# A change to a kernel

A Trainium2 kernel in raw Bass. Each change is traced through the code before it is run; then its result is given, and at the end why.

## The inputs

From the reference program:

~~~python
D_MODEL = 1024
BATCH = 1
SEQ = 256
DEPTH = 1
N_MIXERS = 2
N_ATTN_LAYERS = (DEPTH + N_MIXERS - 1) // N_MIXERS
N_FOURIER_LAYERS = DEPTH // N_MIXERS
N_DIFF_HEADS = 8
DIFF_HEAD_DIM = D_MODEL // N_DIFF_HEADS // 2
DIFF_V_DIM = 2 * DIFF_HEAD_DIM
Q_BLOCK = 128
N_FOURIER_GROUPS = 4
FOURIER_GROUP_DIM = D_MODEL // N_FOURIER_GROUPS
N_EXPERT_GROUPS = 4
EXPERTS_PER_GROUP = 4
N_EXPERTS = N_EXPERT_GROUPS * EXPERTS_PER_GROUP
EXPERT_TOP_K = 2
D_EXPERT = D_MODEL // 2
N_ADA = 6
ADA_INIT_SCALE = 0.5
EPS = 1e-6
N_ATTN_HEADS = 8
ATTN_HEAD_DIM = 64
KV_LATENT = 256
N_IDX_HEADS = 8
IDX_HEAD_DIM = 32
TOPK_MAX = 256
N_RWKV_HEADS = 8
RWKV_HEAD_DIM = 64
DECAY_LORA = 64
AAA_LORA = 64
GATE_LORA = 160
N_GROUPS = 4
EXPERTS_PER_GROUP_2 = 8
N_EXPERTS_2 = N_GROUPS * EXPERTS_PER_GROUP_2
D_EXPERT_2 = 512
TOP_K_EXPERTS = 2
NORM_EPS = 1e-6
GN_EPS = 64e-5
ATTN_W = N_ATTN_HEADS * ATTN_HEAD_DIM
RWKV_W = N_RWKV_HEADS * RWKV_HEAD_DIM
IDX_Q_W = N_IDX_HEADS * IDX_HEAD_DIM
def setup_inputs(seed=0):
    out = dict(first_inputs(seed))
    for name, value in second_inputs(seed + 1).items():
        if name != "x":
            out[name + "_2"] = value
    return out
def setup_inputs(seed=0):
    import zlib
    import numpy as np
    out = dict(_drawn_inputs(seed))
    spreads = {}
    factors = {'norm_mix': 6.666,
     'norm_ffn': 4.158,
     'attn_lam_q1': 3.155,
     'attn_lam_k1': 102.712,
     'attn_lam_q2': 6.639,
     'attn_lam_k2': 8.0,
     'attn_subln': 4.716,
     'router_group_b': 8.0,
     'router_expert_b': 7.964,
     'mix_norm_g_2': 4.313,
     'kv_norm_g_2': 28.621,
     'q_norm_g_2': 30.375,
     'k_norm_g_2': 32.938,
     'rwkv_w2_2': 5.41,
     'rwkv_a0_2': 7.459,
     'rwkv_k_k_2': 200.0,
     'rwkv_k_a_2': 8.0,
     'rwkv_ln_w_2': 200.0,
     'rwkv_ln_b_2': 197.439,
     'moe_norm_g_2': 14.388,
     'router_expert_bias_2': 32.474,
     'rwkv_w0_2': 2.686}
    for name, (base, spread) in spreads.items():
        noise = np.random.default_rng([zlib.crc32(name.encode()), seed]).standard_normal(out[name].shape)
        drawn = base * np.exp(spread * noise) if base else spread * noise
        out[name] = __import__('jax').numpy.asarray(drawn.astype(out[name].dtype))
    for name, factor in factors.items():
        out[name] = (out[name] * factor).astype(out[name].dtype)
    return out
~~~

## The kernel

This version passes the check below. Parts that the changes do not touch are left out, as marked.

~~~python
import math
from contextlib import ExitStack
import numpy as np
import concourse.bass as bass
from concourse import mybir
F32 = mybir.dt.float32
I32 = mybir.dt.int32
ALU = mybir.AluOpType
ACT = mybir.ActivationFunctionType
X = mybir.AxisListType.X
P = 128
S = 256
D = 1024
NT = S // P
KC = D // P
EPS = 1e-6
CELL = 4096
# ... lines 18 to 32 left out
def build(nc, inp, out, debug=None, until=99):
    ctx = ExitStack()
    with ctx:
# ... lines 36 to 38 left out
        def sem(name):
            if name not in sems:
                sems[name] = nc.alloc_semaphore(name)
            return sems[name]
# ... lines 43 to 49 stand in the diff
            nc.all_engine_barrier()
        def chain(eng, name):
            count = [0]
            def step(ins):
# ... lines 54 to 57 left out
        v_step = chain(nc.vector, "v_chain")
        p_step = chain(nc.gpsimd, "p_chain")
        ring = sb("ring", 6 * CELL)
        side = sb("side", 2 * CELL)
        acc = sb("acc", 6 * D)
        tmp = sb("tmp", CELL)
# ... lines 64 to 69 left out
        before = sb("before", P)
# ... lines 71 to 84 left out
        ps = [ctx.enter_context(nc.psum_tensor(f"ps{i}", [P, 512], F32)) for i in range(8)]
        x3 = x_sb[:, :].rearrange("p (t d) -> p t d", t=NT)
        xn3 = xn_sb[:, :].rearrange("p (t d) -> p t d", t=NT)
        hT = hT_sb[:, :].rearrange("p (c s) -> p c s", c=KC)
        g_b = gate_rows[:, :].rearrange("p (g d) -> p g d", g=2)
        def cell(i, kc=8, w=512):
            return ring[:, i * CELL:i * CELL + kc * w].rearrange("p (c n) -> p c n", c=kc)
        def w_cols(ap, a, b):
            return ap[:, a:b].rearrange("(c p) n -> p c n", p=P)
# ... lines 94 to 111 left out
        def load_ada(sp, w, first, n, base):
            for i in range(first, first + n):
# ... lines 114 to 116 left out
                sp.dma_start(side_slot(g), w_cols(w, i * AW, (i + 1) * AW)).then_inc(
# ... lines 118 to 133 left out
        def ada_columns(pe, vecs, bank, name, wait):
            pe.wait_ge(sem(wait[0]), wait[1])
            for n, m in enumerate(vecs):
# ... lines 137 to 155 left out
        def rms_vector(v, n, out3, weight=None, name="xn_ready"):
# ... lines 157 to 161 left out
            for t in range(NT):
                if weight is None:
# ... lines 164 to 177 left out
        def hT_vector(v, n):
            v.wait_ge(sem("mod_done"), n + 1)
            for c in range(KC):
# ... lines 181 to 183 left out
                v.tensor_scalar(hT[:, c, :], ps[4 + c // 2][:, o:o + S], modc[:, (2 * (n % 2)) * KC + c:(2 * (n % 2)) * KC + c + 1],
                                modc[:, (2 * (n % 2) + 1) * KC + c:(2 * (n % 2) + 1) * KC + c + 1],
                                ALU.mult, ALU.add).then_inc(sem("hT_done"), 1)
        with nc.Block() as block:
            @block.sync
            def _(sp):
                sp.dma_start(x3, inp["x"][0].rearrange("(t p) d -> p t d", p=P)).then_inc(sem("x_loaded"), 16)
                sp.wait_ge(sem("rows_zero"), 1)
                for rows, st, spec in ((rowsA, stA, ROWS_A), (rowsB, stB, ROWS_B)):
                    for name, n in spec:
                        src = inp[name]
# ... lines 195 to 197 left out
                for i, name in enumerate(("q_norm_g_2", "k_norm_g_2")):
                    for h in range(2):
                        sp.dma_start(rowsB[nB + i:nB + i + 1, h * 64:(h + 1) * 64], inp[name]).then_inc(
                            sem("rows_loaded"), 16)
                mu = inp["rwkv_mu_2"].rearrange("a n -> (a n)")
# ... lines 203 to 206 left out
                load_ada(sp, inp["ada_w"][0], 0, 8, 0)
                for i in range(6):
                    sp.dma_start(cell(i), w_cols(inp["attn_w_in"][0], i * 512, (i + 1) * 512)).then_inc(
                        sem(f"m1_loaded{i}"), 16)
                for i, name in enumerate(("attn_lam_q1", "attn_lam_k1", "attn_lam_q2", "attn_lam_k2")):
                    sp.dma_start(lam_in[:, i, :], inp[name][0:1, :].broadcast_to((P, 64))).then_inc(
                        sem("lam_loaded"), 16)
                for i, m in enumerate((2, 5)):
                    sp.dma_start(g_b[:, i, :], inp["ada_b"][0:1, m * D:(m + 1) * D].broadcast_to((P, D))).then_inc(
# ... lines 216 to 218 left out
            def _(pool):
                pool.memset(tmp[:, 0:2 * P], 0.0).then_inc(sem("rows_zero"), 1)
                pool.wait_ge(sem("rows_zero"), 1)
                p_step(pool.memset(ident[:, :], 0.0))
                p_step(pool.memset(ones[:, :], 1.0))
                p_step(pool.memset(headones[:, :], 1.0))
                p_step(pool.affine_select(out=ident[:, :], in_=ident[:, :], compare_op=ALU.not_equal, fill=1.0, base=0,
                                          pattern=[[-1, P]], channel_multiplier=1))
                p_step(pool.affine_select(out=before[:, :], in_=ones[:, :], compare_op=ALU.is_gt, fill=0.0, base=0,
                                          pattern=[[1, P]], channel_multiplier=-1))
                p_step(pool.memset(headones[0:64, 64:128], 0.0))
                p_step(pool.memset(headones[64:128, 0:64], 0.0))
                pool.iota(slot_ids[:, :], pattern=[[1, SLOTS]], base=0, channel_multiplier=0,
                          allow_small_or_imprecise_dtypes=True).then_inc(sem("const"), 1)
            @block.tensor
            def _(pe):
                pe.wait_ge(sem("const"), 1)
                pe.wait_ge(sem("rows_loaded"), 16 * N_ROW_DMAS)
                pe.transpose(ps[0][:, 0:P], rowsA, ident[:, :])
                pe.transpose(ps[0][:, P:2 * P], rowsB, ident[:, :]).then_inc(sem("cols_psum"), 1)
                ada_columns(pe, (0, 1), 1, "modc_psum", ("ada_used", 8))
                hT_tensor(pe, 0)
            @block.scalar
            def _(act):
                act.wait_ge(sem("x_loaded"), 16)
                rms_scalar(act, 0, xn_sb)
                act.wait_ge(sem("cols_done"), 2)
                act.activation(cond[:, :], colsA[:, 0:16], ACT.Sigmoid).then_inc(sem("sig_c"), 1)
            @block.vector
            def _(v):
                v.wait_ge(sem("cols_psum"), 1)
                v.tensor_copy(colsA[:, :], ps[0][:, 0:P]).then_inc(sem("cols_done"), 1)
                v.tensor_copy(colsB[:, :], ps[0][:, P:2 * P]).then_inc(sem("cols_done"), 1)
                rms_vector(v, 0, xn3)
                v.wait_ge(sem("sig_c"), 1)
                v_step(v.tensor_tensor(cond[:, :], cond[:, :], colsA[:, 0:16], ALU.mult))
                sum_ada(v, 0, 8, 0, 0)
# ... lines 256 to 271 left out
        with nc.Block() as block:
            @block.sync
            def _(sp):
                load_ada(sp, inp["ada_w"][0], 8, 16, 0)
            @block.tensor
            def _(pe):
                for m in range(16):
# ... lines 279 to 284 left out
                    w = cell(m // 4)
# ... lines 286 to 303 left out
            def _(act):
                act.wait_ge(sem("lam_sums"), 1)
                act.activation(lam[:, 2:4], lam[:, 0:2], ACT.Exp).then_inc(sem("lam_exp"), 1)
                for m in range(16):
                    act.wait_ge(sem("qk_psum"), m + 1)
                    act.activation(qkT[:, m, :], ps[m % 4][:, 0:S], ACT.Copy).then_inc(sem("qk_out"), 1)
                for g in range(4):
                    t, n = g // 2, g % 2
                    act.wait_ge(sem("v_psum"), g + 1)
                    act.activation(v3[:, t, n * 512:(n + 1) * 512], ps[4 + g][:, :], ACT.Copy).then_inc(sem("v_out"), 1)
# ... lines 314 to 341 left out
        with nc.Block() as block:
            @block.sync
            def _(sp):
                for i in range(2):
                    sp.dma_start(cell(4 + i), w_cols(inp["attn_w_out"][0], i * 512, (i + 1) * 512)).then_inc(
                        sem(f"wo1_loaded{i}"), 16)
            @block.gpsimd
            def _(pool):
                pool.iota(dist, pattern=[[P, NT], [-1, S]], base=0, channel_multiplier=1,
                          allow_small_or_imprecise_dtypes=True).then_inc(sem("dist"), 1)
# ... lines 352 to 386 left out
            def _(act):
                for u in range(U + 1):
                    if u < U:
                        act.wait_ge(sem("att_max"), u + 1)
                        for w in range(2):
                            act.activation(e_a[:, u % 2, w * S:(w + 1) * S], sS[:, u % 2, w * S:(w + 1) * S], ACT.Exp,
                                           bias=st_a[:, 4 * u + w:4 * u + w + 1], scale=0.125,
                                           accum_out=st_a[:, 4 * u + 2 + w:4 * u + 3 + w]).then_inc(sem("att_exp"), 1)
                    if u >= 1:
                        act.wait_ge(sem("att_aT_psum"), u)
                        act.activation(aT[:, (u - 1) % 2, :], ps[4 + (u - 1) % 2][:, 0:S], ACT.Copy).then_inc(sem("att_aT"), 1)
# ... lines 398 to 458 left out
            def _(sp):
                load_router(sp, 0, inp["router_group_w"][0], inp["router_expert_w"][0].rearrange("d g e -> d (g e)"),
                            inp["router_group_b"], inp["router_expert_b"].rearrange("a g e -> a (g e)"))
# ... lines 462 to 481 left out
            def _(act):
                for t in range(NT):
                    act.activation(tmp[:, t * D:(t + 1) * D], o3[:, t, :], ACT.Square).then_inc(sem("o_sq"), 1)
                act.wait_ge(sem("o_ms"), 1)
                act.activation(st_a[:, 16:32], st_a[:, 0:16], ACT.Sqrt).then_inc(sem("o_root"), 1)
                rms_scalar(act, 1, xn_sb)
            @block.vector
            def _(v):
                v.wait_ge(sem("o_sq"), 2)
                v_step(v.tensor_reduce(st_a[:, 32:48], tmp[:, 0:2 * D].rearrange("p (g d) -> p g d", d=P), X, ALU.add))
                v.tensor_scalar(st_a[:, 0:16], st_a[:, 32:48], 1.0 / P, EPS, ALU.mult, ALU.add).then_inc(sem("o_ms"), 1)
                v.wait_ge(sem("o_root"), 1)
                v_step(v.reciprocal(st_a[:, 48:64], st_a[:, 16:32]))
                og = acc[:, 3072:5120].rearrange("p (g d) -> p g d", d=P)
                v.tensor_tensor(og, og, st_a[:, 48:64].unsqueeze(2).broadcast_to((P, 16, P)), ALU.mult).then_inc(sem("o_normed"), 1)
                for c in range(H):
                    v.wait_ge(sem("oT_psum"), 2 * (c // 2) + 2)
                    o = (c % 2) * S
                    v.tensor_scalar(oT[:, c, :], ps[4 + c // 2][:, o:o + S], sub08, None, ALU.mult).then_inc(sem("oT_done"), 1)
                residual(v, 0, None, 0, "y1")
                rms_vector(v, 1, xn3)
                v.tensor_copy(small[:, 20:21], small[:, 14:15]).then_inc(sem("mod_done"), 1)
                hT_vector(v, 1)
# ... lines 505 to 534 left out
                def _(pool):
                    pool.iota(prio, pattern=[[-1, 8]], base=8, channel_multiplier=0,
                              allow_small_or_imprecise_dtypes=True).then_inc(sem("prio"), 1)
                @block.tensor
                def _(pe):
                    pe.wait_ge(sem(f"router{k}"), 64 if has_bg else 48)
                    for t in range(NT):
                        for c in range(KC):
                            last = pe.matmul(ps[0][:, t * NR:(t + 1) * NR], hT[:, c, t * P:(t + 1) * P], rw[:, c, :],
                                             start=(c == 0), stop=(c == KC - 1))
                    last.then_inc(sem("logits"), 1)
                    pe.wait_ge(sem("masked"), k + 1)
                    pe.matmul(ps[1][:, 0:ne], before[:, :], mask[:, 0, 0:ne], start=True, stop=True)
                    pe.matmul(ps[1][:, ne:2 * ne], ones[:, :], mask[:, 0, 0:ne], start=True, stop=False)
                    pe.matmul(ps[1][:, ne:2 * ne], before[:, :], mask[:, 1, 0:ne], start=False, stop=True)
                    pe.matmul(ps[1][:, 2 * ne:3 * ne], ones[:, :], mask[:, 0, 0:ne], start=True, stop=False)
                    pe.matmul(ps[1][:, 2 * ne:3 * ne], ones[:, :], mask[:, 1, 0:ne], start=False, stop=True).then_inc(
                        sem("places"), 1)
                @block.scalar
                def _(act):
                    act.wait_ge(sem("g_shifted"), k + 1)
                    act.activation(gs, gs, ACT.Exp).then_inc(sem("g_exp"), 1)
                    act.wait_ge(sem("d12"), k + 1)
                    act.activation(d12, d12, ACT.Exp).then_inc(sem("d12_exp"), 1)
# ... lines 559 to 622 left out
        def experts(k, ne, wg, wu, wd, sides=None, more_loads=None):
# ... lines 624 to 638 left out
            def dst(e, j):
                i = 3 * e + j
                return cell(i) if j < 2 else cell(i, 4, 1024)
# ... lines 642 to 644 left out
            def load_pair(sp, pair, it, wait):
                for j in range(3):
                    if wait:
                        sp.wait_ge(sem(("gate_used", "up_used", "down_used")[j] + n), it)
                    for e in range(2):
                        sp.dma_start(dst(e, j), src(j, 2 * pair + e)).then_inc(sem(f"moe{n}_loaded{3 * e + j}"), 16)
            with nc.Block() as block:
                @block.sync
                def _(sp):
                    load_pair(sp, 0, 0, False)
                    if sides is not None:
                        sides(sp, 0)
                    with sp.Fori(1, NP) as pair:
                        load_pair(sp, pair, pair, True)
                        if sides is not None:
                            sides(sp, pair)
                    rounds = sp.value_load(rounds_i[0:1, 0:1], min_val=1, max_val=ROUNDS)
                    with sp.If(rounds > 1):
                        with sp.Fori(1, rounds) as q:
                            with sp.Fori(0, NP) as pair:
                                load_pair(sp, pair, q * NP + pair, True)
                    sp.nop()
                    if more_loads is not None:
# ... lines 668 to 737 left out
                def _(act):
# ... lines 739 to 748 left out
                    with act.Fori(0, rounds * NP) as it:
                        act.wait_ge(sem("gate_used" + n), it + 1)
                        act.activation(hid, gate_ps[:, :], ACT.Sigmoid).then_inc(sem("sig_done" + n), 1)
# ... lines 752 to 754 left out
                        act.activation(outb[:, 512:1024], out_ps[1][:, :], ACT.Copy).then_inc(sem("out1_done" + n), 1)
                @block.vector
                def _(v):
# ... lines 758 to 770 left out
                    def body(it, side):
# ... lines 772 to 782 left out
                        if side is not None:
# ... lines 784 to 791 left out
                    if sides is None:
# ... lines 793 to 813 left out
        def ada2_side(eng, it):
            sync = eng is nc.sync
            for j in range(ADA_PER_PAIR):
                ws = side[:, j * 2048:(j + 1) * 2048].rearrange("p (c n) -> p c n", c=8)
                if isinstance(it, int):
                    wsrc = inp["ada_w_2"][0][:, (ADA_PER_PAIR * it + j) * AW:(ADA_PER_PAIR * it + j + 1) * AW]
                    a = acc[:, (ADA_PER_PAIR * it + j) * AW:(ADA_PER_PAIR * it + j + 1) * AW]
                elif sync:
                    wsrc = inp["ada_w_2"][0][:, bass.ds(it * (ADA_PER_PAIR * AW) + j * AW, AW)]
# ... lines 823 to 842 left out
        if until > 4:
            experts(0, 16, inp["expert_w_gate"][0], inp["expert_w_up"][0], inp["expert_w_down"][0], sides=ada2_side,
                    more_loads=lambda sp: sp.dma_start(
                        g_b[:, 0, :], inp["norm_final"].rearrange("(a n) -> a n", a=1).broadcast_to((P, D))).then_inc(
# ... lines 847 to 850 left out
        give_back()
        w_in = inp["w_in_2"][0]
        MIX_CELLS = 4
        SH0 = 1064
# ... lines 855 to 861 stand in the diff
        def p2_load(sp, i, dst, src):
# ... lines 863 to 869 stand in the diff
            pe.wait_ge(sem(f"p2_loaded{i % MIX_CELLS}"), p2_loads[i])
        def p2(i, kc=8, w=512):
            return cell(i % MIX_CELLS, kc, w)
        q_tok = tmp[:, 0:1024].rearrange("p (t d) -> p t d", t=NT)
# ... lines 874 to 880 left out
        mixed = ring[:, 4 * CELL:4 * CELL + 15 * S].rearrange("p (c s) -> p c s", c=15)
        lora = p2(LORA, 1, 4096)[:, 0, :]
# ... lines 883 to 886 left out
        with nc.Block() as block:
            @block.sync
            def _(sp):
                for i in range(4):
                    p2_load(sp, i, p2(i), w_cols(w_in, *pieces[i]))
                for i, m in enumerate((2, 5)):
                    sp.dma_start(side[:, i * D:(i + 1) * D], inp["ada_b_2"][0:1, m * D:(m + 1) * D].broadcast_to((P, D))).then_inc(
                        sem("gb2_loaded"), 16)
                for r in range(4):
                    sp.dma_start(krep[:, :, r * 32:(r + 1) * 32], w_cols(w_in, 1024, 1056)).then_inc(sem("ki_loaded"), 16)
                sp.dma_start(wi_w, w_cols(w_in, 1056, 1064)).then_inc(sem("ki_loaded"), 16)
                p2_wait(sp, 4)
                p2_load(sp, 4, p2(4), w_cols(w_in, *pieces[4]))
                p2_wait(sp, 5)
                p2_load(sp, 5, p2(5)[:, :, 0:288], w_cols(w_in, *pieces[5]))
                p2_wait(sp, LORA)
                sp.wait_ge(sem("lora_zero"), 1)
                p2_load(sp, LORA, lora[0:64, 0:512], inp["rwkv_w2_2"][0])
                p2_load(sp, LORA, lora[64:128, 0:512], inp["rwkv_a2_2"][0])
                p2_load(sp, LORA, lora[:, 512:1024], inp["rwkv_g2_2"][0][0:128, :])
                p2_load(sp, LORA, lora[0:32, 1024:1536], inp["rwkv_g2_2"][0][128:160, :])
                p2_load(sp, LORA, lora[:, 1536:3584].rearrange("p (c n) -> p c n", c=2),
                        inp["w_kv_up_2"][0].rearrange("(c p) n -> p c n", p=P))
                p2_wait(sp, GATE0)
                p2_load(sp, GATE0, p2(GATE0), w_cols(w_in, GA0, GA0 + 512))
            @block.gpsimd
            def _(pool):
                pool.memset(mixed[:, 14, :], 0.0).then_inc(sem("mixed_zero"), 1)
                pool.wait_ge(sem("mixed_zero"), 1)
                for m in (M_STRICT, M_INCL, M_16, M_OFF, M_16L, chunk_of):
                    p_step(pool.memset(m, 0.0 if m is M_OFF else 1.0))
# ... lines 918 to 935 left out
                pool.wait_ge(sem("p2_used"), LORA - MIX_CELLS + 1)
                pool.memset(lora[:, 1024:1536], 0.0).then_inc(sem("lora_zero"), 1)
            @block.tensor
            def _(pe):
# ... lines 940 to 946 left out
                for t in range(NT):
                    if t == 0:
                        p2_ready(pe, 0)
                    for c in range(KC):
                        last = pe.matmul(ps[t][:, :], hT[:, c, t * P:(t + 1) * P], p2(0)[:, c, :], start=(c == 0), stop=(c == KC - 1))
                    last.then_inc(sem("pj_q"), 1)
                last_q = last
                p2_ready(pe, 1)
                for t in range(NT):
                    for c in range(KC):
                        last = pe.matmul(ps[2][:, t * S:(t + 1) * S], hT[:, c, t * P:(t + 1) * P], p2(1)[:, c, 0:S],
                                         start=(c == 0), stop=(c == KC - 1))
                last.then_inc(sem("pj_kv"), 1)
                for j in range(2):
                    for c in range(KC):
                        last = pe.matmul(ps[3][:, j * S:(j + 1) * S], p2(1)[:, c, S + j * P:S + (j + 1) * P], hT[:, c, :],
# ... lines 963 to 966 left out
                for c in range(KC):
                    last = pe.matmul(ps[4][:, 0:S], krep[:, c, :], hT[:, c, :], start=(c == 0), stop=(c == KC - 1))
                for t in range(NT):
                    for c in range(KC):
                        last = pe.matmul(ps[4][:, S + t * 8:S + (t + 1) * 8], hT[:, c, t * P:(t + 1) * P], wi_w[:, c, :],
# ... lines 972 to 982 left out
                for m in range(15):
# ... lines 984 to 986 left out
                    if o == 0:
                        p2_ready(pe, i)
                    if m >= 4:
                        pe.wait_ge(sem("mixed_done"), m - 3)
                    for c in range(KC):
                        last = pe.matmul(ps[m % 4][0:n, 0:S], p2(i)[:, c, o:o + n], hT[:, c, :], start=(c == 0), stop=(c == KC - 1))
# ... lines 993 to 996 left out
            def _(act):
                rms_scalar(act, 2, xn_sb)
                rms_scalar(act, 3, xn_sb)
                for t in range(NT):
                    act.wait_ge(sem("pj_q"), t + 1)
                    act.activation(q_tok[:, t, :], ps[t][:, :], ACT.Copy).then_inc(sem("pj_q_out"), 1)
                act.wait_ge(sem("pj_kv"), 1)
                act.activation(tmp[:, 1024:1536], ps[2][:, :], ACT.Copy).then_inc(sem("pj_kv_out"), 1)
                act.wait_ge(sem("pj_qi"), 1)
                act.activation(tmp[:, 1536:2048], ps[3][:, :], ACT.Copy).then_inc(sem("pj_qi_out"), 1)
                act.wait_ge(sem("pj_ki"), 1)
                act.activation(kiT, ps[4][:, 0:S], ACT.Copy).then_inc(sem("pj_ki_out"), 1)
                act.activation(w_idx, ps[4][:, S:S + 16], ACT.Copy, scale=1.0 / 16.0).then_inc(sem("pj_ki_out"), 1)
                act.wait_ge(sem("omm"), 1)
                act.wait_ge(sem("mixed_zero"), 1)
                for m in range(15):
                    n = 32 if m == 14 else P
                    act.wait_ge(sem("pj_shift"), m + 1)
                    act.activation(mixed[0:n, m, :], ps[m % 4][0:n, 0:S], ACT.Copy, scale=omm[0:n, m:m + 1]).then_inc(
# ... lines 1016 to 1058 left out
        lg = acc[:, 2048:2560].rearrange("p (b s) -> p b s", b=2)
        ee = acc[:, 2560:3072].rearrange("p (b s) -> p b s", b=2)
        eT = acc[:, 3072:3584].rearrange("p (b s) -> p b s", b=2)
        st6 = acc[:, 3584:3840]
# ... lines 1063 to 1069 stand in the diff
                          allow_small_or_imprecise_dtypes=True).then_inc(sem("dst2"), 1)
                for t in range(NT):
                    pool.wait_ge(sem("idx_score"), t + 1)
                    pool.affine_select(out=work[:, t, :], in_=work[:, t, :], compare_op=ALU.is_ge, fill=-BIG, base=t * P,
                                       pattern=[[-1, S]], channel_multiplier=1).then_inc(sem("idx_causal"), 1)
                pool.wait_ge(sem("drop_raw"), 1)
                for t in range(NT):
                    pool.affine_select(out=drop[:, t, :], in_=drop[:, t, :], compare_op=ALU.is_ge, fill=-1.0, base=t * P,
                                       pattern=[[-1, S]], channel_multiplier=1).then_inc(sem("drop"), 1)
            @block.tensor
            def _(pe):
# ... lines 1081 to 1102 left out
                p2_ready(pe, LORA)
# ... lines 1104 to 1170 left out
            def _(act):
# ... lines 1172 to 1186 left out
                for i in range(4):
                    n, t = i // 2, i % 2
                    act.wait_ge(sem("kv_psum"), i + 1)
                    act.activation((k_tok, vv_tok)[n][:, t, :], (ps[7] if t == 0 else ps[4])[:, :], ACT.Copy).then_inc(
# ... lines 1191 to 1197 left out
                for u in range(17):
# ... lines 1199 to 1204 left out
                    if u >= 1:
# ... lines 1206 to 1208 left out
                        act.activation(eT[:, (u - 1) % 2, :], ps[4 + (u - 1) % 2][:, 0:S], ACT.Copy).then_inc(sem("sa_eT"), 1)
# ... lines 1210 to 1299 left out
        c5 = 5 * CELL
        def ch4(a):
            return a.rearrange("p (c s) -> p c s", c=4)
        aa, LL, kk, gg = [ring[:, c5 + i * 1024:c5 + (i + 1) * 1024] for i in range(4)]
# ... lines 1304 to 1314 left out
        with nc.Block() as block:
            @block.gpsimd
            def _(pool):
                p_step(pool.memset(t1, 1.0))
                pool.memset(t1.rearrange("p (n c) -> p n c", c=C)[:, :, 0:1], 0.0).then_inc(sem("scan_mask"), 1)
            @block.tensor
            def _(pe):
# ... lines 1322 to 1347 left out
                turn(0, ring[:, 4 * CELL + 2048:4 * CELL + 3072], 0, "v")
# ... lines 1349 to 1362 left out
            def _(act):
                act.activation(tw[0:64, :], mixed[0:64, 12, :], ACT.Tanh).then_inc(sem("tanh"), 1)
                act.activation(sgl, mixed[:, 13:15, :], ACT.Sigmoid).then_inc(sem("sgl"), 1)
                act.wait_ge(sem("w_psum"), 1)
                for c in range(4):
                    act.activation(ch4(ePrev)[:, c, :], ps[c // 2][:, (c % 2) * S:(c % 2 + 1) * S], ACT.Sigmoid,
                                   bias=colB("rwkv_w0_2", c)).then_inc(sem("wa_out"), 1)
                act.wait_ge(sem("a_psum"), 1)
                for c in range(4):
                    act.activation(ch4(aa)[:, c, :], ps[2 + c // 2][:, (c % 2) * S:(c % 2 + 1) * S], ACT.Sigmoid,
                                   bias=colB("rwkv_a0_2", c)).then_inc(sem("wa_out"), 1)
                act.wait_ge(sem("gate_psum"), 1)
                for n in range(2):
                    last = act.activation(gg[:, n * 512:(n + 1) * 512], ps[4 + n][:, :], ACT.Copy)
# ... lines 1377 to 1382 left out
                def tok(w, banks):
                    act.wait_ge(sem("tok_psum"), w + 1)
                    for t in range(NT):
                        last = act.activation(toks[:, w, t, :], ps[banks + t][:, :], ACT.Copy)
# ... lines 1387 to 1439 left out
        rbT = ring[:, 4 * CELL:4 * CELL + 2048].rearrange("p (u n) -> p u n", u=16)
        HT = ring[:, 4 * CELL + 2048:4 * CELL + 3072].rearrange("p (u n) -> p u n", u=8)
        Gs = acc[:, 0:1024].rearrange("p (t h d) -> p t h d", t=NT, h=8)
        Yv = acc[:, 1024:2048].rearrange("p (t h d) -> p t h d", t=NT, h=8)
        y_tok = acc[:, 2048:3072].rearrange("p (t h d) -> p t h d", t=NT, h=8)
        MT = side[:, 4096:6144].rearrange("p (q c d) -> p q c d", q=4, c=NC)
        NN = ring[:, c5:c5 + 2048].rearrange("p (q c d) -> p q c d", q=4, c=NC)
# ... lines 1447 to 1449 left out
        exp_g = [ring[:, c5 + 2048 + i * 256:c5 + 2048 + (i + 1) * 256] for i in range(2)]
        AKT = [ring[:, c5 + 2560 + i * 128:c5 + 2560 + (i + 1) * 128] for i in range(2)]
        RKT = [ring[:, c5 + 2816 + i * 128:c5 + 2816 + (i + 1) * 128] for i in range(2)]
        QA, QTA, QB, QTB, PTA, PTB, OTM, UH = range(8)
        with nc.Block() as block:
            def mat(b, i, n=1):
                return W2[b][:, i * P:(i + n) * P]
            def inst(u):
# ... lines 1458 to 1463 stand in the diff
                for u in range(16):
                    h, t, js, q, b = inst(u)
                    if u >= 2:
                        pool.wait_ge(sem("i_maps"), u - 1)
                    for i, src in enumerate((b_tk, v_tk)):
                        p_step(pool.tensor_tensor(exp_v[b][:, i * S:(i + 1) * S].rearrange("p (c d) -> p c d", c=4),
                                                  src[:, t, h * 64:(h + 1) * 64].unsqueeze(1).broadcast_to((P, 4, 64)), cm, ALU.mult))
                    pool.memset(small[:, 60:61], 0.0).then_inc(sem("i_spread"), 1)
                    pool.wait_ge(sem("i_spread"), u + 1)
            @block.tensor
            def _(pe):
                def start_(u):
                    h, t, js, q, b = inst(u)
                    B = 4 * b
# ... lines 1478 to 1480 left out
                    pe.matmul(ps[B][:, 0:S], ch4(bT_)[js, q, T], tl[js, 0:2, q, T], start=True, stop=True)
                    pe.matmul(ps[B + 1][:, 0:S], ch4(kT_)[js, q, T], tl[js, 0:2, q, T], start=True, stop=True)
                    pe.matmul(ps[B + 2][:, 0:P], ch4(aT_)[js, q, T], ch4(bT_)[js, q, T], start=True, stop=True).then_inc(
                        sem("i_prod"), 1)
                def steps(u):
                    h, t, js, q, b = inst(u)
                    B = 4 * b
                    hs = slice(h * 64, (h + 1) * 64)
                    def level(n, Q, QT, last_level):
                        def f():
# ... lines 1491 to 1493 left out
                            pe.matmul(ps[B][:, 0:P], mat(b, QT), mat(b, Q), start=True, stop=True)
                            if not last_level:
                                last = pe.matmul(ps[B][:, P:S], mat(b, Q), mat(b, QT), start=True, stop=True)
                            else:
                                last = pe.matmul(ps[B][:, P:S], mat(b, Q), mat(b, QT), start=True, stop=True)
                            last.then_inc(sem(f"i_sq{b}"), 1)
                        return f
                    def grow(n, Q, PT):
                        def f():
                            pe.wait_ge(sem(f"i_q{b}"), 4 * (u // 2) + n)
                            pe.wait_ge(sem(f"i_pt{b}"), 5 * (u // 2) + n - 1)
                            pe.matmul(ps[B + 1][:, 0:P], mat(b, Q), mat(b, PT), start=True, stop=True).then_inc(sem(f"i_gr{b}"), 1)
                        return f
                    def off1():
                        pe.wait_ge(sem(f"i_pt{b}"), 5 * (u // 2) + 4)
                        pe.transpose(ps[B + 2][:, 0:P], mat(b, PTB), ident[:, :]).then_inc(sem(f"i_pd{b}"), 1)
                    def off2():
                        pe.wait_ge(sem(f"i_off{b}"), 2 * (u // 2) + 1)
                        pe.matmul(ps[B + 2][:, P:S], mat(b, OTM), mat(b, QA), start=True, stop=True).then_inc(sem(f"i_xt{b}"), 1)
                        pe.matmul(ps[B + 3][:, 0:64], AKT[b], v_tk[:, t, hs], start=True, stop=True)
                        pe.matmul(ps[B + 3][:, 64:128], RKT[b], v_tk[:, t, hs], start=True, stop=True).then_inc(sem(f"i_u{b}"), 1)
                    def off3():
                        pe.wait_ge(sem(f"i_off{b}"), 2 * (u // 2) + 2)
                        pe.matmul(ps[B + 1][:, 0:P], mat(b, QB), mat(b, PTB), start=True, stop=True).then_inc(sem(f"i_gr{b}"), 1)
                    def solve():
                        pe.wait_ge(sem(f"i_pt{b}"), 5 * (u // 2) + 5)
                        pe.wait_ge(sem(f"i_ud{b}"), u // 2 + 1)
                        pe.matmul(ps[B][:, 0:64], mat(b, PTA), mat(b, UH)[:, 0:64], start=True, stop=True)
                        pe.matmul(ps[B][:, 64:P], mat(b, PTA), a_tk[:, t, hs], start=True, stop=True)
                        pe.matmul(ps[B + 1][js, 0:P], a_tk[:, t, hs], mat(b, PTA), start=True, stop=True).then_inc(sem("i_sol"), 1)
                    def maps():
                        pe.wait_ge(sem("i_gh"), u + 1)
                        pe.wait_ge(sem("i_spread"), u + 1)
                        pe.matmul(ps[B + 2][js, 0:S], mat(b, UH)[:, 64:P], exp_v[b][:, 0:S], start=True, stop=True)
                        pe.matmul(ps[B + 2][js, S:2 * S], b_tk[:, t, hs], exp_g[b], start=True, stop=False)
                        pe.matmul(ps[B + 2][js, S:2 * S], k_tk[:, t, hs], exp_v[b][:, S:2 * S], start=False, stop=True).then_inc(
# ... lines 1530 to 1539 stand in the diff
                    h, t, js, q, b = inst(u)
                    B = 4 * b
                    def sq(n, dst):
                        def f():
                            act.wait_ge(sem(f"i_sq{b}"), 3 * (u // 2) + n)
                            act.activation(mat(b, dst, 2), ps[B][:, 0:S], ACT.Copy).then_inc(sem(f"i_q{b}"), 1)
                        return f
                    def uh():
                        act.wait_ge(sem(f"i_u{b}"), u // 2 + 1)
                        act.activation(mat(b, UH)[:, 0:64], ps[B + 3][:, 0:64], ACT.Copy).then_inc(sem(f"i_ud{b}"), 1)
                        act.activation(Yv[:, t, h, :], ps[B + 3][:, 64:P], ACT.Copy)
                    def sol():
                        act.wait_ge(sem("i_sol"), u + 1)
                        act.activation(HT[js, 2 * q + t, :], ps[B + 1][js, 0:P], ACT.Copy)
                    def nmap():
                        act.wait_ge(sem("i_maps"), u + 1)
                        act.wait_ge(sem("i_mdone"), u + 1)
# ... lines 1557 to 1564 stand in the diff
            def _(v):
                v_step(v.memset(SS[:, :, 0, :], 0.0))
                def steps(u):
                    h, t, js, q, b = inst(u)
                    B = 4 * b
                    def first():
                        v.wait_ge(sem("i_prod"), u + 1)
                        v.tensor_tensor(mat(b, QTA), ps[B][:, P:S], M_16, ALU.mult)
                        v_step(v.tensor_tensor(mat(b, QA), ps[B + 2][:, 0:P], M_16L, ALU.mult))
                        v.tensor_tensor(mat(b, PTA), mat(b, QTA), ident[:, :], ALU.add).then_inc(sem(f"i_q{b}"), 1)
                        v.wait_ge(sem(f"i_q{b}"), 4 * (u // 2) + 1)
                        v.tensor_tensor(rbT[:, u, :], ps[B][:, 0:P], M_INCL, ALU.mult)
                        v.tensor_tensor(mat(b, OTM), ps[B][:, P:S], M_OFF, ALU.mult)
                        v.tensor_tensor(RKT[b], ps[B + 1][:, 0:P], M_INCL, ALU.mult)
                        v.tensor_tensor(AKT[b], ps[B + 1][:, P:S], M_STRICT, ALU.mult).then_inc(sem(f"i_pt{b}"), 1)
                    def grown(n, src, dst):
                        def f():
                            v.wait_ge(sem(f"i_gr{b}"), 4 * (u // 2) + n)
                            v.tensor_tensor(mat(b, dst), ps[B + 1][:, 0:P], mat(b, src), ALU.add).then_inc(sem(f"i_pt{b}"), 1)
                            v.wait_ge(sem(f"i_pt{b}"), 5 * (u // 2) + n + 1)
                        return f
                    def pd():
                        v.wait_ge(sem(f"i_pd{b}"), u // 2 + 1)
                        v.tensor_copy(mat(b, QA), ps[B + 2][:, 0:P]).then_inc(sem(f"i_off{b}"), 1)
                    def xt():
                        v.wait_ge(sem(f"i_xt{b}"), u // 2 + 1)
                        v.tensor_copy(mat(b, QB), ps[B + 2][:, P:S]).then_inc(sem(f"i_off{b}"), 1)
                    def sol():
                        v.wait_ge(sem("i_sol"), u + 1)
                        v_step(v.tensor_copy(Gs[:, t, h, :], ps[B][:, 0:64]))
                        v.tensor_copy(mat(b, UH)[:, 64:P], ps[B][:, 64:P])
# ... lines 1596 to 1598 left out
                    def maps():
                        v.wait_ge(sem("i_maps"), u + 1)
                        v.tensor_tensor(MT[js, q, 4 * t:4 * t + 4, :], ps[B + 2][js, 0:S].rearrange("p (c d) -> p c d", c=4),
                                        ident[js, js].unsqueeze(1).broadcast_to((64, 4, 64)), ALU.add).then_inc(sem("i_mdone"), 1)
                    return [first, grown(1, PTA, PTB), grown(2, PTB, PTA), grown(3, PTA, PTB), pd, xt, grown(4, PTB, PTA), sol, maps]
                for pair in range(8):
                    for fa, fb in zip(steps(2 * pair), steps(2 * pair + 1)):
                        fa()
                        fb()
        if debug and until <= 7.2:
            debug(nc, sem, locals())
            return
        sa_sb = [acc[:, 4096 + t * 512:4096 + (t + 1) * 512].rearrange("p (h d) -> p h d", h=8) for t in range(NT)]
# ... lines 1612 to 1618 stand in the diff
                    if c:
                        pe.wait_ge(sem("state"), 2 * c)
                    for par in range(2):
                        js = slice(par * 64, par * 64 + 64)
# ... lines 1623 to 1656 left out
            def _(act):
                act.wait_ge(sem("y_centred"), 1)
                act.activation(sq7, acc[:, 2048:3072], ACT.Square).then_inc(sem("y_sq"), 1)
                act.wait_ge(sem("y_var"), 1)
                act.activation(st7, st7, ACT.Sqrt).then_inc(sem("y_root"), 1)
            @block.vector
            def _(v):
# ... lines 1664 to 1670 left out
                for t in range(NT):
# ... lines 1672 to 1678 left out
                    v_step(v.tensor_tensor(y_tok[:, t, :, :], ps[4][:, :].rearrange("p (h d) -> p h d", h=8), Yv[:, t, :, :], ALU.add))
# ... lines 1680 to 1701 left out
                v_step(v.tensor_tensor(side[:, 0:1024], side[:, 0:1024], gg, ALU.mult))
        if debug and until <= 7.5:
            debug(nc, sem, locals())
            return
# ... lines 1706 to 1775 stand in the diff
                v.tensor_copy(small[:, 20:21], small[:, 14:15]).then_inc(sem("mod_done"), 1)
                hT_vector(v, 3)
        with nc.Block() as block:
            @block.sync
            def _(sp):
                load_router(sp, 1, inp["router_group_w_2"][0], inp["router_expert_w_2"][0], None, inp["router_expert_bias_2"])
# ... lines 1782 to 1785 left out
        experts(1, 32, inp["expert_w_gate_2"][0], inp["expert_w_up_2"][0], inp["expert_w_down_2"][0])
        with nc.Block() as block:
            @block.sync
            def _(sp):
                sp.dma_start(out[0].rearrange("(t p) d -> p t d", p=P), x3).then_inc(sem("stored"), 16)
                sp.wait_ge(sem("stored"), 16)
# ... lines 1792 to 1794 left out
def kernel(**inputs):
# ... lines 1796 to 1798 left out
    arrays, inp = {}, {}
    for name, value in inputs.items():
# ... lines 1801 to 1804 left out
        inp[name] = nc.dram_tensor("in_" + name, a.shape, mybir.dt.from_np(a.dtype), kind="ExternalInput").ap()
    out = nc.dram_tensor("out_x", OUT_SHAPE, F32, kind="ExternalOutput").ap()
    build(nc, inp, out)
    r = run_bass_kernel_spmd(nc, [arrays], core_ids=[0])
    return r.results[0]["out_x"]
~~~

## The check

Each version is built for the chip and then run in the instruction-level simulator with its race detector on. The run must end, and the outputs must be finite and agree with the reference within bounds. A version can fail by a data race, a semaphore race, a deadlock, NaN or inf, wrong values, a read of memory that it has not written, or a refusal by the build. The simulator fills memory that was never written with NaN and refuses most reads of bytes that still belong to an earlier tile.

## Change 1, to the kernel above

~~~diff
--- before.py
+++ after.py
@@ -43,7 +43,7 @@
         KEPT = {"v_chain", "p_chain", "ssq", "ms_done", "root", "x_ready", "xn_ready", "hT_psum", "hT_done", "mod_done",
                 "modc_psum", "g_psum", "g_out", "prio", "logits", "masked", "places", "g_shifted", "g_exp", "d12",
                 "d12_exp", "nf_loaded", "ada2_used0", "ada2_used1", "ada2_used2", "p2_used", "p2_loaded0",
-                "p2_loaded1", "p2_loaded2", "p2_loaded3"}
+                "p2_loaded1", "p2_loaded2", "p2_loaded3", "branch_loaded0", "branch_loaded1", "out_loaded0"}
         def give_back():
             old = sorted(n for n in sems if n not in KEPT)
             nc.clear_and_free_semaphores([sems.pop(n) for n in old])
@@ -855,7 +855,7 @@
         GA0 = SH0 + 1824
         pieces = [(0, 512), (512, 1024), (SH0, SH0 + 512), (SH0 + 512, SH0 + 1024), (SH0 + 1024, SH0 + 1536),
                   (SH0 + 1536, GA0)]
-        LORA, GATE0, BRA, BRR, OUT0 = 6, 7, 11, 12, 13
+        LORA, GATE0 = 6, 7
         def p2_wait(sp, i):
             if i >= MIX_CELLS:
                 sp.wait_ge(sem("p2_used"), i - MIX_CELLS + 1)
@@ -863,7 +863,7 @@
             sp.dma_start(dst, src).then_inc(sem(f"p2_loaded{i % MIX_CELLS}"), 16)
         p2_loads = {}
         count = [0] * MIX_CELLS
-        for i in range(15):
+        for i in range(GATE0 + 4):
             count[i % MIX_CELLS] += 5 if i == LORA else 1
             p2_loads[i] = 16 * count[i % MIX_CELLS]
         def p2_ready(pe, i):
@@ -1063,7 +1063,14 @@
         TAKEN = -3.3e38
         TOPK = 64
         kv_up = lora[:, 1536:3584].rearrange("p (c n) -> p c n", c=2)
+        def load_gates(sp, i):
+            p2_load(sp, GATE0 + i, p2(GATE0 + i), w_cols(w_in, GA0 + i * 512, GA0 + (i + 1) * 512))
+        gates_sb = p2(GATE0).rearrange("p (k t) (w n) -> p w k t n", t=NT, w=4)
         with nc.Block() as block:
+            @block.sync
+            def _(sp):
+                load_gates(sp, 1)
+                load_gates(sp, 2)
             @block.gpsimd
             def _(pool):
                 pool.iota(dst2, pattern=[[P, NT], [-1, S]], base=0, channel_multiplier=1,
@@ -1458,6 +1465,13 @@
                 h, t = u // NT, u % NT
                 jo = (h % 2) * 64
                 return h, t, slice(jo, jo + 64), h // 2, u % 2
+            @block.sync
+            def _(sp):
+                load_gates(sp, 3)
+            GATE_AFTER = (0, 2, 7, 9)
+            GATE_BEFORE = (0, None, 1, 2, 3, None)
+            def gate_bank(i):
+                return ps[4 * (i % 2) + 3][:, P:2 * P]
             @block.gpsimd
             def _(pool):
                 cm = chunk_of.unsqueeze(2).broadcast_to((P, 4, 64))
@@ -1530,10 +1544,22 @@
                             sem("i_maps"), 1)
                     return [lambda: start_(u), level(1, QA, QTA, False), level(2, QB, QTB, False), grow(2, QB, PTA),
                             level(3, QA, QTA, True), grow(3, QA, PTB), grow(4, QB, PTA), off1, off2, off3, solve, maps]
+                def gate_product(i):
+                    m, t = i // NT, i % NT
+                    if i % 8 == 0:
+                        p2_ready(pe, GATE0 + m // 4)
+                    if i >= 2:
+                        pe.wait_ge(sem("side_gate_out"), i - 1)
+                    for c in range(KC):
+                        last = pe.matmul(gate_bank(i), p2(GATE0 + m // 4)[:, c, (m % 4) * P:(m % 4 + 1) * P],
+                                         hT[:, c, t * P:(t + 1) * P], start=(c == 0), stop=(c == KC - 1))
+                    last.then_inc(sem("side_gate"), 1)
                 for pair in range(8):
-                    for fa, fb in zip(steps(2 * pair), steps(2 * pair + 1)):
+                    for k, (fa, fb) in enumerate(zip(steps(2 * pair), steps(2 * pair + 1))):
                         fa()
                         fb()
+                        if k in GATE_AFTER:
+                            gate_product(4 * pair + GATE_AFTER.index(k))
             @block.scalar
             def _(act):
                 def steps(u):
@@ -1557,8 +1583,19 @@
                         act.activation(NN[js, q, 4 * t:4 * t + 4, :], ps[B + 2][js, S:2 * S].rearrange("p (c d) -> p c d", c=4),
                                        ACT.Copy).then_inc(sem("i_end"), 1)
                     return [sq(1, QB), sq(2, QA), sq(3, QB), uh, sol, nmap]
+                def gate_sigmoid(i):
+                    m, t = i // NT, i % NT
+                    act.wait_ge(sem("side_gate"), max(i + 1, 2))
+                    act.activation(gates_sb[:, m // 4, m % 4, t, :], gate_bank(i), ACT.Sigmoid).then_inc(sem("side_gate_out"), 1)
                 for pair in range(8):
-                    for fa, fb in zip(steps(2 * pair), steps(2 * pair + 1)):
+                    for k, (fa, fb) in enumerate(zip(steps(2 * pair), steps(2 * pair + 1))):
+                        g = GATE_BEFORE[k]
+                        if pair == 0 and g in (0, 1):
+                            if g:
+                                gate_sigmoid(0)
+                                gate_sigmoid(1)
+                        elif g is not None:
+                            gate_sigmoid(4 * pair + g)
                         fa()
                         fb()
             @block.vector
@@ -1612,7 +1649,15 @@
         sq7 = acc[:, 5120:6144]
         st7 = small[:, 24:40]
         orT = ch4(side[:, 0:1024])
+        branch_w = [cell(i, 4, 1024) for i in range(2)]
+        out_w = [cell(2), cell(4)]
         with nc.Block() as block:
+            @block.sync
+            def _(sp):
+                for i, name in enumerate(("w_branch_attn_2", "w_branch_rwkv_2")):
+                    sp.dma_start(branch_w[i], inp[name][0].rearrange("(c p) n -> p c n", p=P)).then_inc(
+                        sem(f"branch_loaded{i}"), 16)
+                sp.dma_start(out_w[0], w_cols(inp["w_out_2"][0], 0, 512)).then_inc(sem("out_loaded0"), 16)
             @block.tensor
             def _(pe):
                 for c in range(NC - 1):
@@ -1706,70 +1751,45 @@
         give_back()
         mrg = acc[:, 2048:4096].rearrange("p (c s) -> p c s", c=8)
         mrg_half = acc[:, 0:2048].rearrange("p (c s) -> p c s", c=8)
-        gates_sb = ring[:, 4 * CELL:5 * CELL].rearrange("p (c s) -> p c s", c=16)
         with nc.Block() as block:
             @block.sync
             def _(sp):
-                for i in range(8, 11):
-                    p2_load(sp, i, p2(i), w_cols(w_in, GA0 + (i - GATE0) * 512, GA0 + (i - GATE0 + 1) * 512))
-                for i, name in ((BRA, "w_branch_attn_2"), (BRR, "w_branch_rwkv_2")):
-                    sp.wait_ge(sem("p3_used"), i - MIX_CELLS - GATE0 + 1)
-                    p2_load(sp, i, p2(i, 4, 1024), inp[name][0].rearrange("(c p) n -> p c n", p=P))
-                for i in range(2):
-                    sp.wait_ge(sem("p3_used"), OUT0 + i - MIX_CELLS - GATE0 + 1)
-                    p2_load(sp, OUT0 + i, p2(OUT0 + i), w_cols(inp["w_out_2"][0], i * 512, (i + 1) * 512))
+                sp.dma_start(out_w[1], w_cols(inp["w_out_2"][0], 512, 1024)).then_inc(sem("out_loaded1"), 16)
             @block.tensor
             def _(pe):
                 for m in range(16):
-                    if m % 4 == 0:
-                        p2_ready(pe, GATE0 + m // 4)
-                    if m >= 4:
-                        pe.wait_ge(sem("side_gate_out"), m - 3)
-                    for c in range(KC):
-                        last = pe.matmul(ps[m % 4][:, 0:S], p2(GATE0 + m // 4)[:, c, (m % 4) * P:(m % 4 + 1) * P], hT[:, c, :],
-                                         start=(c == 0), stop=(c == KC - 1))
-                    if m % 4 == 3:
-                        last.then_inc(sem("p3_used"), 1)
-                    else:
-                        last.then_inc(sem("gates"), 1)
-                for m in range(16):
                     if m % 8 == 0:
-                        p2_ready(pe, BRA + m // 8)
+                        pe.wait_ge(sem(f"branch_loaded{m // 8}"), 16)
                     if m >= 4:
                         pe.wait_ge(sem("branch_out"), m - 3)
                     src_ = oaT if m < 8 else orT
                     for c in range(4):
-                        last = pe.matmul(ps[4 + m % 4][:, 0:S], p2(BRA + m // 8, 4, 1024)[:, c, (m % 8) * P:(m % 8 + 1) * P],
+                        last = pe.matmul(ps[4 + m % 4][:, 0:S], branch_w[m // 8][:, c, (m % 8) * P:(m % 8 + 1) * P],
                                          src_[:, c, :], start=(c == 0), stop=(c == 3))
                     last.then_inc(sem("branch"), 1)
                 pe.wait_ge(sem("branch_out"), 16)
                 for g in range(4):
                     t, n = g // 2, g % 2
                     if t == 0:
-                        p2_ready(pe, OUT0 + n)
+                        pe.wait_ge(sem(f"out_loaded{n}"), 16)
                     for c in range(KC):
-                        last = pe.matmul(ps[g][:, :], mrg[:, c, t * P:(t + 1) * P], p2(OUT0 + n)[:, c, :],
+                        last = pe.matmul(ps[g][:, :], mrg[:, c, t * P:(t + 1) * P], out_w[n][:, c, :],
                                          start=(c == 0), stop=(c == KC - 1))
                     last.then_inc(sem("y3"), 1)
                 hT_tensor(pe, 3)
             @block.scalar
             def _(act):
-                for m in range(16):
-                    if m % 4 == 3:
-                        act.wait_ge(sem("p3_used"), m // 4 + 1)
-                    else:
-                        act.wait_ge(sem("gates"), 3 * (m // 4) + m % 4 + 1)
-                    act.activation(gates_sb[:, m, :], ps[m % 4][:, 0:S], ACT.Sigmoid).then_inc(sem("side_gate_out"), 1)
                 rms_scalar(act, 4, xn_sb)
             @block.vector
             def _(v):
                 for m in range(16):
                     v.wait_ge(sem("branch"), m + 1)
-                    v.wait_ge(sem("side_gate_out"), m + 1)
+                    b_, g_ = [a.rearrange("p (t n) -> p t n", t=NT) for a in (ps[4 + m % 4][:, 0:S], mrg_half[:, m % 8, :])]
                     if m < 8:
-                        v.tensor_tensor(mrg[:, m, :], ps[4 + m % 4][:, 0:S], gates_sb[:, m, :], ALU.mult).then_inc(sem("branch_out"), 1)
+                        v.tensor_tensor(mrg[:, m, :].rearrange("p (t n) -> p t n", t=NT), b_,
+                                        gates_sb[:, m // 4, m % 4, :, :], ALU.mult).then_inc(sem("branch_out"), 1)
                     else:
-                        v_step(v.tensor_tensor(mrg_half[:, m - 8, :], ps[4 + m % 4][:, 0:S], gates_sb[:, m, :], ALU.mult))
+                        v_step(v.tensor_tensor(g_, b_, gates_sb[:, m // 4, m % 4, :, :], ALU.mult))
                         v.tensor_tensor(mrg[:, m - 8, :], mrg[:, m - 8, :], mrg_half[:, m - 8, :], ALU.add).then_inc(sem("branch_out"), 1)
                 residual(v, 0, None, 0, "y3")
                 rms_vector(v, 4, xn3)
~~~

### Trace

1. Hunks in order.
 - KEPT gains branch_loaded0/1 and out_loaded0.
 - BRA, BRR and OUT0 go, and `p2_loads` now runs to index 10.
 - The sparse-attention block gets `load_gates` 1 and 2 (cells 0 and 1). `gates_sb` becomes a view of cell 3.
 - The inverse block gets `load_gates(sp, 3)` (cell 2), `GATE_AFTER`, `GATE_BEFORE` and `gate_bank`.
 - PE gets 32 `gate_product` calls into columns 128:256 of ps[3] and ps[7].
 - ACT gets 32 `gate_sigmoid` calls.
 - The state block loads the branch weights into cells 0 and 1, and out_w[0] into cell 2.
 - The last block loads out_w[1] into cell 4, loses its gate products, and reads the new `gates_sb`.

2. Load counts. `count` gives index 7: cell 3, two loads, 32. Index 8: cell 0, loads 0, 4, 8, so 48. Index 9: cell 1, also 48. Index 10: cell 2, one for piece 2, five for LORA, one more: 7 loads, 112. Each of these four `p2_ready` waits for the full total of its cell, and the p2 semaphores are in KEPT. The counts agree.

3. Do the early loads overwrite live data? Cells 0 and 1 held pieces 4 and 5, read in the projection block, which ends before the load. Cell 2 held lora and `kv_up`; load 3 comes two blocks later, after the scan block. Whether buffers defined in the lines left out sit in cells 0 to 2 is not printed, so that point cannot be settled.

4. Does `gates_sb` overwrite weights still needed? It maps (w=m//4, k=m%4, t) to chunk 2k+t, columns 128w to 128w+127 of cell 3. Products 0 and 1 (m=0) read columns 0:128 of all chunks. Sigmoid 0 writes chunk 0, columns 0:128, after `max(i + 1, 2)` = 2, when both are complete. Sigmoid 2 writes columns 0:128 of chunk 2, while products 2 and 3 read 128:256. Sigmoid 8 (m=4) writes columns 128:256 after side_gate 9; their readers were products 2 and 3. Sigmoid 31 writes columns 384:512 of chunk 7; products 6 and 7 read those. This aliasing holds.

5. Can the queues lock? In pair 0, products 0 and 1 have no output wait, and come after start and level 2. ACT runs sq1 and sq2, then sigmoids 0 and 1, then sq3. Product 2 needs side_gate_out 1, product 3 needs 2. In pair 3, products 12 to 15 need 11 to 14, from sigmoids 10 to 13. Sigmoid 12 precedes sq1 and product 12 follows only the starts; sigmoid 15 precedes sol and product 15 follows off3, before solve. In pair 7 the last product, 31, needs 30. No cycle appears.

6. Accumulation. The Trainium skill's PSUM page says `first_mm` clears the bits of the whole bank in the written quadrants. PE issues the eight matmuls of a gate product with nothing between them, and the off2 matmuls into ps[B+3] are single start-and-stop groups. No open group is cut.

7. Banks. The Trainium skill's PSUM page says that two engines on one bank and quadrant at once collide even at disjoint columns, so every pairing with off2 and uh needs an order. Take pair p, with u0 in bank 3 and u1 in bank 7.
 Product 4p+1 goes to bank 7. Its sigmoid is before sq3 on ACT; the next PE write to bank 7 is off2(u1). `grow(4)` waits for i_q 4p+4, which sq3 raises, and ACT is strict FIFO, so sigmoid 4p+1 precedes. The same chain covers sigmoid 4p.

8. Product 4p+2 goes to bank 3, after off1 (k=7). The next PE step is off2(u0):
 `pe.wait_ge(sem(f"i_off{b}"), 2 * (u // 2) + 1)`, then a matmul to ps[2], then `pe.matmul(ps[B + 3][:, 0:64], AKT[b], ...)`, which is bank 3. Is sigmoid 4p+2, reading ps[3][:, 128:256], finished? It starts at side_gate 4p+3. Its increment to side_gate_out 4p+3 is first needed by product 4p+4. i_off comes from the vector `pd`, which waits only for i_pd from off1. No path leads from that sigmoid to off2. For pair 0: product 2 ends, ACT starts reading bank 3, and PE goes through one matmul into bank 3. `pd` can already have finished during the eight gate matmuls. The two accesses are unordered and close in time.

9. Product 4p+3 goes to bank 7, after off3 (k=9). It waits for side_gate_out 4p+2, the sigmoid before sq3. uh(u1) reads `ps[B + 3][:, 0:64]` and `[:, 64:P]` of bank 7 after i_u1, later on ACT than sigmoid 4p+2 and uh(u0). off3 waits only for i_off from the vector engine. The wait for i_ud stands in solve, k=10, after the product. So PE writes bank 7 while ACT may be reading it. The bytes are disjoint; the bank and quadrants are the same. A second unordered pair, in all eight pairs.

10. Do the surrounding lines keep the bank rule elsewhere? The oT reader waits for `2 * (c // 2) + 2`, both halves of a bank, before reading the first. The projection into ps[2] signals once after both halves. The printed code thus separates engines by bank, and the new placements do not.

11. Later blocks. branch_loaded0/1 and out_loaded0 cross `give_back` and are kept. out_loaded1 is made and waited for in the last block. Cell 4 held rbT and HT, whose use ends before that block. `gates_sb[:, m // 4, m % 4, :, :]` is [128, 2, 128], matching b_, and mrg_half matches too. The removed ACT waits go with the removed PSUM reads; the block end orders the gates.

12. The values look right and no hang appears. The fault found is the unordered ACT and PE access to banks 3 and 7, met first at sigmoid 2 against off2 in pair 0. Its bytes do not overlap, so the forecast depends on bank conflicts being counted, which the check's notion of a race includes. A bank conflict is the likely first failure.

Verdict before the run: it fails with a data race (chance of passing: 35 in 100).

### Result

The version failed with a data race.

~~~text
PsumBankConflict: PSUM bank conflict (core 0): Activation READ(ps3) and the earlier PE WRITE(ps3) both use PSUM bank 3, partitions 0-31, and nothing orders them: the earlier instruction is PE instruction #1498 and engine Activation is only synchronized with PE instructions through #1495.
Prior Instruction I-4194 :  PE Matmult out=[dt.float32@ps3_set+64:[[512, 128], [1, 64]]] in=[dt.float32@side_set:[[8192, 128], [1, 64]], dt.float32@ring_set+23296:[[24576, 128], [1, 128]]] start_tensor_calc=True stop_tensor_calc=True tile_size=(128, 128) tile_position=(0, 0)  update:S[i_u0]++1
Current Instruction I-5080 : ACT Activation wait:S[side_gate]>=3 out=[dt.float32@ring_set+13312:[[24576, 128], [1, 128]]] in=[dt.float32@ps3_set+128:[[512, 128], [1, 128]], 0, 1, 0] func=ActivationFunctionType.Sigmoid  update:S[side_gate_out]++1
~~~

## Trying a fix

Step 8: ACT I-5080, side_gate>=3, is sigmoid 2 reading ps3; PE I-4194 (#1498, update i_u0) is off2's RKT matmul, beyond ACT's #1495. Step 9's bank 7 pair is mended too; i_ud moves to uh's second read, which it left uncovered.

~~~diff
--- before.py
+++ after.py
@@ -1525,4 +1525,5 @@
                         pe.wait_ge(sem(f"i_off{b}"), 2 * (u // 2) + 1)
                         pe.matmul(ps[B + 2][:, P:S], mat(b, OTM), mat(b, QA), start=True, stop=True).then_inc(sem(f"i_xt{b}"), 1)
+                        pe.wait_ge(sem("side_gate_out"), 4 * (u // 2) + 3)
                         pe.matmul(ps[B + 3][:, 0:64], AKT[b], v_tk[:, t, hs], start=True, stop=True)
                         pe.matmul(ps[B + 3][:, 64:128], RKT[b], v_tk[:, t, hs], start=True, stop=True).then_inc(sem(f"i_u{b}"), 1)
@@ -1551,4 +1552,6 @@
                     if i >= 2:
                         pe.wait_ge(sem("side_gate_out"), i - 1)
+                    if i % 4 == 3:
+                        pe.wait_ge(sem("i_ud1"), i // 4 + 1)
                     for c in range(KC):
                         last = pe.matmul(gate_bank(i), p2(GATE0 + m // 4)[:, c, (m % 4) * P:(m % 4 + 1) * P],
@@ -1573,6 +1576,6 @@
                     def uh():
                         act.wait_ge(sem(f"i_u{b}"), u // 2 + 1)
-                        act.activation(mat(b, UH)[:, 0:64], ps[B + 3][:, 0:64], ACT.Copy).then_inc(sem(f"i_ud{b}"), 1)
-                        act.activation(Yv[:, t, h, :], ps[B + 3][:, 64:P], ACT.Copy)
+                        act.activation(mat(b, UH)[:, 0:64], ps[B + 3][:, 0:64], ACT.Copy)
+                        act.activation(Yv[:, t, h, :], ps[B + 3][:, 64:P], ACT.Copy).then_inc(sem(f"i_ud{b}"), 1)
                     def sol():
                         act.wait_ge(sem("i_sol"), u + 1)
~~~

Sigmoid 4p+2 stands before uh and needs only product 4p+2, so off2 can wait for it; uh(u1) needs only off2, so product 4p+3 can wait for i_ud1. No cycle appears and every count stays. Product 4p+4 after the old uh likely rests on a left-out i_end wait in start_. The remaining risk is a hidden fault, such as a left-out buffer in cells 0 to 2. Chance of passing: 84 in 100.

The patched version passed the check.

The run confirms that the three edits together clear the check, though the patched version was not run on a chip; no edit was tested alone. The patch cures the fault. It gives up the overlap of sigmoid 4p+2 with `AKT` and `RKT`, and of `uh` of the odd instance with product 4p+3; `solve` now also waits for the `Yv` copy. The forecast's `i_end` wait was a guess at left-out lines, and the patched version does not need it for product 4p+4: `i_ud0` now follows the second read of `uh`, and `solve` waits for it before PE reaches that product.

## Why change 1 failed

The rule that decides the case is in the message and on the Trainium skill's PSUM page: accesses of two engines need an order by bank and quadrant, even for disjoint columns. Before the change the gate products stood in a later block, so no sigmoid read bank 3 beside `off2`.

A chip could be harmed, since nothing keeps the two accesses apart: the same page measures `PSUM_COLLISION` and wrong data for readers when TensorE writes and ScalarE reads overlap.

The trace in hindsight. Step 8 decided it: it named sigmoid 4p+2 against `off2` in bank 3, and pair 0 is the case reported.

Step 9's second fault, `uh` of the odd instance against product 4p+3 in bank 7, appears in no message. The patched version orders that pair through `i_ud1`, so no run shows whether the check would have reported it.

The result settles step 12's doubt whether disjoint columns in one bank count. Step 3's open point, other buffers in cells 0 to 2, rested on left-out lines. The patched version kept those loads and passed, so the check found no fault there.

To carry over. When new work is put into spare columns of a PSUM bank that another sequence uses, check in both directions that each engine's access is ordered, directly or through a chain, after the other engine's last access to the same bank and quadrant, since disjoint columns give no protection.
